# A change to a kernel

A Trainium2 kernel in Tile. Each change is traced through the code before it is run; then its result is given, and at the end why.

## The inputs

From the reference program:

~~~python
D_MODEL = 1024
BATCH = 1
SEQ = 256
DEPTH = 2
HEAD_DIM = 64
Q_BLOCK = 128
NSA_HEADS = 8
NSA_KV_HEADS = 2
CMP_LEN = 32
CMP_STRIDE = 16
CMP_HIDDEN = 256
SLC_LEN = 64
SLC_TOPN = 16
NSA_WINDOW = 512
FORCE_SCORE = 1e4
SB_HEADS = 4
SWA_HEADS = 4
SWA_KV_HEADS = 2
SWA_WINDOW = 128
NUM_BUCKETS = 32
MAX_DISTANCE = 128
N_BIAS_HEADS = NSA_HEADS + SWA_HEADS
D_FF = 2816
NORM_EPS = 1e-6
NEG_INF = -1e30
N_BRANCHES = 3
SPLIT_SIZES = (
    NSA_HEADS * HEAD_DIM,
    NSA_KV_HEADS * HEAD_DIM, NSA_KV_HEADS * HEAD_DIM,
    NSA_KV_HEADS * HEAD_DIM, NSA_KV_HEADS * HEAD_DIM,
    NSA_KV_HEADS * HEAD_DIM, NSA_KV_HEADS * HEAD_DIM,
    3 * NSA_HEADS,
    SB_HEADS * HEAD_DIM, SB_HEADS * HEAD_DIM, SB_HEADS * HEAD_DIM,
    SWA_HEADS * HEAD_DIM, SWA_KV_HEADS * HEAD_DIM, SWA_KV_HEADS * HEAD_DIM,
    N_BRANCHES * D_MODEL,
)
D_IN = sum(SPLIT_SIZES)
SPLIT_POINTS = tuple(int(p) for p in np.cumsum(SPLIT_SIZES)[:-1])
GRID_W = 64
CTX_LEN = 256
EPS = 1e-6
def setup_inputs(seed=0):
    out = dict(first_inputs(seed))
    for name, value in second_inputs(seed + 1).items():
        if name != "x":
            out[name + "_2"] = value
    return out
def setup_inputs(seed=0):
    import zlib
    import numpy as np
    out = dict(_drawn_inputs(seed))
    spreads = {}
    factors = {'ffn1_norm': 3.906,
     'mix_norm': 3.49,
     'nsa_q_norm': 8.0,
     'nsa_k_norm': 8.0,
     'swa_q_norm': 8.0,
     'swa_k_norm': 8.0,
     'swa_sinks': 62.592,
     'ffn2_norm': 4.733,
     'norm_mix_g_2': 4.305,
     'norm_mlp_g_2': 25.041,
     'hy_conv_b_2': 4.547,
     'attn_sink_2': 8.0,
     'final_g_2': 20.576,
     'ret_log_rate_2': 27.712,
     'od_w_in_2': 8.0,
     'od_w_out_2': 8.0}
    for name, (base, spread) in spreads.items():
        noise = np.random.default_rng([zlib.crc32(name.encode()), seed]).standard_normal(out[name].shape)
        drawn = base * np.exp(spread * noise) if base else spread * noise
        out[name] = jnp.asarray(drawn.astype(out[name].dtype))
    for name, factor in factors.items():
        out[name] = (out[name] * factor).astype(out[name].dtype)
    return out
~~~

## The kernel

This version passes the check below. Parts that the changes do not touch are left out, as marked.

~~~python
import math
from contextlib import ExitStack
import numpy as np
import concourse.bacc as bacc
import concourse.bass as bass
import concourse.tile as tile
from concourse import mybir
from concourse.bass_utils import run_bass_kernel_spmd
F32 = mybir.dt.float32
F32R = mybir.dt.float32r
AF = mybir.ActivationFunctionType
ALU = mybir.AluOpType
AX = mybir.AxisListType
PS = bass.MemoryType.PSUM
DRAM = bass.MemoryType.DRAM
D = 1024
S = 256
F1 = 2816
F2 = 4096
# ... lines 20 to 25 stand in the diff
def consts():
    c = {}
    p = np.arange(128)
    c["ident"] = np.eye(128, dtype=np.float32)
    i = np.arange(384)
# ... lines 31 to 48 left out
    t = np.arange(S)
# ... lines 50 to 75 left out
class Net:
# ... lines 77 to 84 left out
        self.tp = pool("tp", 4, space=PS)
# ... lines 86 to 96 left out
    def setup(self):
# ... lines 98 to 100 left out
        self.x = self.act.tile([128, 2, D], F32, name="x")
# ... lines 102 to 108 left out
        ps = self.tp.tile([128, 16], F32, name="tp")
# ... lines 110 to 146 left out
        ps = self.tp.tile([128, 2, 128], F32, name="tp")
# ... lines 148 to 167 left out
    def gain(self, name, l):
        if name == "ffn1_norm":
            return self.v0[:, 8 * l:8 * l + 8]
        r = self.vrow[name] + 8 * l
        return self.va[:, r:r + 8]
    def wtile(self, name, shape):
        own = {"wraw": 4, "whi": 3, "wlo": 3}[name]
        more = self.more.get(name, 0)
# ... lines 176 to 179 left out
        self.more_pool, self.more, self.turn = pool, k, {}
# ... lines 181 to 195 left out
    def gemm(self, lhs, nk, src, c0, cn, nt, k_base=0, mid=None, done=None, skew=(False, False)):
# ... lines 197 to 228 left out
    def gemm_t(self, hT, nk, src, c0, cn, tok, skew=False):
# ... lines 230 to 280 left out
            ps = self.tp.tile([128, 2, 256], F32, name="tp")
# ... lines 282 to 311 left out
                ps = self.tp.tile([128, 2, 256], F32, name="tp")
# ... lines 313 to 322 left out
            ps = self.tp.tile([128, 2, 128], F32, name="tp")
# ... lines 324 to 342 left out
    def residual(self, x, lhs, nk, src, f, nxt=None):
# ... lines 344 to 351 left out
    def ffn(self, x, pre, wg, wu, wd, nxt, hook):
        nc, tc = self.nc, self.tc
        lhs, r = pre[1]()
        with tc.tile_pool(name="ffn", bufs=2) as fp:
# ... lines 356 to 359 left out
            for c0 in range(0, F1, 512):
                cn = min(512, F1 - c0)
                nb = cn // 128
                g = self.gemm(lhs, 8, wg, c0, cn, 2)
                u = self.gemm(lhs, 8, wu, c0, cn, 2)
                for t in range(2):
                    sg = fp.tile([128, 512], F32, name="sg")
                    nc.scalar.activation(sg[:, :cn], g[t][:, :cn], AF.Silu, scale=r[:, t:t + 1])
# ... lines 368 to 370 left out
                    ps = self.tp.tile([128, 4, 128], F32, name="tp")
                    for b in range(nb):
                        nc.tensor.transpose(ps[:, b], av[:, b * 128:b * 128 + 128], self.ident)
                    sl = (slice(None), slice(c0 // 128, c0 // 128 + nb), slice(t * 128, t * 128 + 128))
                    nc.scalar.copy(ahi[sl], ps[:, :nb])
                    nc.vector.tensor_sub(alo[sl], ps[:, :nb], ahi[sl].bitcast(F32))
# ... lines 377 to 384 left out
    def bias_strips(self):
# ... lines 386 to 388 left out
        with self.tc.tile_pool(name="bs", bufs=1) as bp:
# ... lines 390 to 395 left out
            ps = self.tp.tile([128, 512], F32, name="tp")
# ... lines 397 to 400 left out
            nc.gpsimd.dma_start(self.bscratch, once.rearrange("(o h) i -> o (h i)", o=1).to_broadcast([128, 12 * 384]))
    def strip(self, pool, h0):
        t = pool.tile([128, 4, 256], F32, name="strip", bufs=2)
# ... lines 404 to 407 left out
    def head_stats(self, mp, src, n, r):
        nc = self.nc
        ss = self.sm.tile([128, 2, 8], F32, name="hs")
        for t in range(2):
            sq = self.act.tile([128, 8, 64], F32, name="junk", bufs=2)
            nc.scalar.activation(sq[:, :n], src[:, t].rearrange("p (h d) -> p h d", d=64), AF.Square)
            nc.vector.tensor_reduce(ss[:, t, :n], sq[:, :n], axis=AX.X, op=ALU.add)
        ms = self.sm.tile([128, 2, 8], F32, name="hm")
        nc.vector.tensor_scalar(ms[:, :, :n], ss[:, :, :n], 1.0 / 64, EPS, op0=ALU.mult, op1=ALU.add)
        nc.gpsimd.tensor_tensor(r, ms[:, :, :n],
                                self.mhalf[:, :2 * n].rearrange("p (t h) -> p t h", t=2), op=ALU.pow)
    def nat(self, mp, w, c0, cn, lhs, r, name):
# ... lines 420 to 422 left out
        for t in range(2):
            nc.scalar.activation(o[:, t, :cn], acc[t][:, :cn], AF.Copy, scale=r[:, t:t + 1])
        return o[:, :, :cn]
    def normed_q(self, mp, src, n, gain, name):
# ... lines 427 to 430 left out
        nc.vector.tensor_mul(v, v, r[:, :, :n, None].to_broadcast([128, 2, n, 64]))
        qT = mp.tile([128, n // 2, 256], F32, name=name, bufs=1)
        for i in range(0, n // 2, 2):
            ps = self.tp.tile([128, 2, 256], F32, name="tp")
# ... lines 435 to 438 left out
            nc.scalar.activation(qT[:, i:i + 2], ps, AF.Copy, scale=gain)
        return qT
    def normed_k(self, mp, src, name):
# ... lines 442 to 444 left out
        kd = mp.tile([128, 2, 2, 2, 64], F32, name="kdup", bufs=1)
        for j in range(2):
            for t in range(2):
                nc.vector.tensor_mul(kd[:, t, :, j], src[:, t].rearrange("p (g d) -> p g d", d=64),
                                     r[:, t, :2, None].to_broadcast([128, 2, 64]))
        return kd
    def put_halves(self, dst0, dst1, ps, gain):
        nc = self.nc
        nc.scalar.activation(dst0, ps[0:64], AF.Copy, scale=gain[0:64])
# ... lines 454 to 467 stand in the diff
        return hi, lo
    def compress(self, mp, kv1, l, out):
        nc, a = self.nc, self.a
        A = self.act.tile([128, 2, 2, 128], F32, name="junk", bufs=2)
        ide = self.ident.rearrange("p (i two) -> p two i", two=2)
        for kv in range(2):
            ps = self.tp.tile([128, 2, 2, 64], F32, name="tp")
# ... lines 475 to 479 left out
            nc.scalar.copy(A[:, kv].rearrange("p g (t i) -> p g t i", t=2), ps)
        B = mp.tile([128, 16, 2, 2, 16], F32, name="nat", bufs=NAT)
        nc.gpsimd.memset(B, 0.0)
        for j in range(16):
            pos = self.vb[:, 36 + l * 16 + j:37 + l * 16 + j]
            nc.vector.tensor_scalar(B[:, j, :, :, 0:15], A[:, :, :, j:j + 113:8], pos, None, op0=ALU.add)
        hp = self.tp.tile([128, 256], F32, name="tp")
        w2 = mp.tile([128, 2, 2, 64], F32, name="cw2", bufs=1)
        for kv, n in enumerate("kv"):
            nc.gpsimd.dma_start(w2[:, kv], a["nsa_cmp_%s_w2" % n][l].rearrange("(h p) m -> p h m", p=128))
        def part(kv, q):
# ... lines 491 to 493 left out
            for jj in range(4):
                j = q * 4 + jj
                c = 32 * (2 * (j % 2) + kv)
                nc.tensor.matmul(hp[c:c + 32], B[:, j, kv].rearrange("p g n -> p (g n)"), raw[:, jj],
                                 start=j < 2, stop=j >= 14)
        def finish():
            hs = mp.tile([128, 256], F32, name="chs", bufs=1)
            nc.scalar.copy(hs, hp)
            pt = self.tp.tile([128, 2, 2, 32], F32, name="tp")
# ... lines 503 to 505 left out
            nc.scalar.activation(th, pt, AF.Tanh, scale=0.5)
            hid = mp.tile([128, 2, 2, 32], F32, name="chid", bufs=1)
            nc.vector.scalar_tensor_tensor(hid, th, 1.0, pt, op0=ALU.add, op1=ALU.mult)
            po = self.tp.tile([32, 2, 64], F32, name="tp")
# ... lines 510 to 513 left out
            nc.scalar.activation(c, po, AF.Copy, scale=0.5)
# ... lines 515 to 519 left out
            nc.vector.tensor_scalar(ms[:32, :1], ss[:32, :1], 1.0 / 64, EPS, op0=ALU.mult, op1=ALU.add)
            r = self.sm.tile([128, 32], F32, name="rs")
            nc.gpsimd.tensor_tensor(r[:32, :1], ms[:32, :1], self.mhalf[:32, :1], op=ALU.pow)
            kd = mp.tile([32, 2, 64], F32, name="ckd", bufs=1)
            for j in range(2):
                nc.vector.tensor_scalar(kd[:, j], kc, r[:32, 0:1], None, op0=ALU.mult)
            ps = self.tp.tile([128, 2, 16], F32, name="tp")
            nc.tensor.transpose(ps.rearrange("p g n -> p (g n)"), kd.rearrange("p j d -> p (j d)"), self.ident[:32, :32])
            kn = self.va[:, self.vrow["nsa_k_norm"] + l:self.vrow["nsa_k_norm"] + l + 1]
            self.put_halves(self.KC[0:64, :, 0], self.KC[64:128, :, 1], ps, kn)
            out.append(vc)
        return [lambda kv=kv, q=q: part(kv, q) for q in range(4) for kv in range(2)] + [finish]
    def key_tiles(self, kd, dst, gain):
        nc = self.nc
        for g in range(2):
            ps = self.tp.tile([128, 2, 128], F32, name="tp")
# ... lines 536 to 542 stand in the diff
    def nsa(self, mp, t, g, qT, strip, sc, vs, vw, vc, gates, yhi, ylo):
        nc = self.nc
        nk = 128 * (t + 1)
# ... lines 546 to 565 stand in the diff
            nc.tensor.matmul(psc[:, pr], qT[:, 2 * g + pr, tok], self.KC[:, g].rearrange("p h n -> p (h n)"), start=True, stop=True)
        C = mp.tile([128, 4, 16], F32, name="C", bufs=2)
        nc.vector.scalar_tensor_tensor(C, psc.rearrange("p a (h n) -> p (a h) n", n=16), 0.125, sc[:, t], op0=ALU.mult, op1=ALU.add)
        mx = self.sm.tile([128, 12], F32, name="mx")
        nc.vector.tensor_reduce(mx[:, 0:4], C, axis=AX.X, op=ALU.max)
        nc.vector.tensor_reduce(mx[:, 4:12].rearrange("p (h b) -> p h b", b=2), S, axis=AX.X, op=ALU.max)
        nm = self.sm.tile([128, 12], F32, name="nm")
        nc.vector.tensor_scalar(nm, mx, -1.0, None, op0=ALU.mult)
        sm = self.sm.tile([128, 12], F32, name="sme")
        nc.vector.tensor_tensor(C, C, nm[:, 0:4, None].to_broadcast([128, 4, 16]), op=ALU.add)
        nc.scalar.activation(C, C, AF.Exp)
        nc.vector.tensor_reduce(sm[:, 0:4], C, axis=AX.X, op=ALU.add)
        for hl in range(4):
            for b in range(2):
                i = 4 + 2 * hl + b
                nc.scalar.activation(S[:, hl, b], S[:, hl, b], AF.Exp, bias=nm[:, i:i + 1], accum_out=sm[:, i:i + 1])
# ... lines 582 to 586 left out
        pc = self.PC[:, g]
        nc.vector.tensor_mul(pc[:, :, g], C, w[:, 0:4, None].to_broadcast([128, 4, 16]))
        for hl in range(4):
            for b in range(2):
                i = 4 + 2 * hl + b
                nc.vector.tensor_scalar(S[:, hl, b], S[:, hl, b], w[:, i:i + 1], None, op0=ALU.mult)
        PT = mp.tile([128, 2 * nb, 4, 128], F32, name="big", bufs=4)
        per = 4 // (2 * nb)
        for h0 in range(0, 4, per):
            ps = self.tp.tile([128, per, 2 * nb, 128], F32, name="tp")
            for j in range(per):
                for b in range(2):
                    for kb in range(nb):
                        nc.tensor.transpose(ps[:, j, b * nb + kb], S[:, h0 + j, b, kb * 128:kb * 128 + 128], self.ident)
            dst = PT[:, :, h0:h0 + per].rearrange("p b h t -> p h b t")
            if (h0 // per) % 2 == 0:
                nc.scalar.copy(dst, ps)
            else:
                nc.vector.tensor_copy(dst, ps)
        psc = self.tp.tile([32, 4, 128], F32, name="tp")
        for hl in range(4):
            nc.tensor.transpose(psc[:, hl], pc[:, hl].rearrange("p g n -> p (g n)"), self.ident)
        pcT = mp.tile([32, 4, 128], F32, name="pcT", bufs=1)
        nc.scalar.copy(pcT, psc)
        y = self.tp.tile([128, 2, 128], F32, name="tp")
        for e in range(2):
            o = y[64 * e:64 * e + 64]
            nc.tensor.matmul(o, vc, pcT[:, e::2], start=True, stop=False)
            for b, v in ((0, vs), (1, vw)):
                for kb in range(nb):
                    nc.tensor.matmul(o, v[:, kb, g * 64:g * 64 + 64], PT[:, b * nb + kb, e::2], start=False,
                                     stop=b == 1 and kb == nb - 1)
        self.put_split(yhi[:, 2 * g:2 * g + 2, tok], ylo[:, 2 * g:2 * g + 2, tok], y)
    def stick(self, mp, skT, sv, yhi, ylo):
# ... lines 621 to 635 stand in the diff
        nc.scalar.activation(E, E, AF.Ln, bias=1.0)
        nc.vector.scalar_tensor_tensor(E, Z, 0.0, E, op0=ALU.max, op1=ALU.add)
        for pr in range(2):
            h = slice(2 * pr, 2 * pr + 2)
            ps = self.tp.tile([128, 2, 256], F32, name="tp")
            nc.tensor.matmul(ps, self.tri, E[:, h, 0:256], start=True, stop=False)
            nc.tensor.matmul(ps[:, :, 128:256], self.ones, E[:, h, 256:384], start=False, stop=True)
            nc.vector.tensor_sub(Z[:, h, 0:256], Z[:, h, 0:256], ps)
        ps = self.tp.tile([128, 4, 128], F32, name="tp")
        nc.tensor.matmul(ps, self.tri, E[:, :, 256:384], start=True, stop=True)
        nc.vector.tensor_sub(Z[:, :, 256:384], Z[:, :, 256:384], ps)
        nc.scalar.activation(Z, Z, AF.Exp)
        y = self.tp.tile([128, 2, 256], F32, name="tp")
        for pr in range(2):
            for e in range(2):
                h = 2 * pr + e
                o = y[64 * e:64 * e + 64, pr]
                nc.tensor.matmul(o, sv[:, 0, h * 64:h * 64 + 64], Z[:, h, 0:256], start=True, stop=False)
                nc.tensor.matmul(o[:, 128:256], sv[:, 1, h * 64:h * 64 + 64], Z[:, h, 256:384], start=False, stop=True)
        self.put_split(yhi[:, 4:6], ylo[:, 4:6], y)
    def swa(self, mp, t, wqT, strip, wv, sink, yhi, ylo):
        nc = self.nc
        nb = t + 1
# ... lines 659 to 674 stand in the diff
        PT = mp.tile([128, nb, 4, 128], F32, name="big", bufs=4)
        per = 4 // nb
        for h0 in range(0, 4, per):
            ps = self.tp.tile([128, per, nb, 128], F32, name="tp")
            for j in range(per):
                for kb in range(nb):
                    nc.tensor.transpose(ps[:, j, kb], S[:, h0 + j, kb * 128:kb * 128 + 128], self.ident)
            nc.scalar.copy(PT[:, :, h0:h0 + per].rearrange("p b h t -> p h b t"), ps)
        y = self.tp.tile([128, 2, 128], F32, name="tp")
        for pr in range(2):
            for e in range(2):
                for kb in range(nb):
                    nc.tensor.matmul(y[64 * e:64 * e + 64, pr], wv[:, kb, pr * 64:pr * 64 + 64], PT[:, kb, 2 * pr + e],
                                     start=kb == 0, stop=kb == nb - 1)
        self.put_split(yhi[:, 6:8, tok], ylo[:, 6:8, tok], y)
    def softmax_sink(self, S, rows, sink):
        nc = self.nc
        mx = self.sm.tile([128, 4], F32, name="smx")
        nc.vector.tensor_reduce(mx, S, axis=AX.X, op=ALU.max)
        nc.vector.tensor_tensor(mx, mx, sink, op=ALU.max)
        nm = self.sm.tile([128, 4], F32, name="snm")
        nc.vector.tensor_scalar(nm, mx, -1.0, None, op0=ALU.mult)
        sm = self.sm.tile([128, 4], F32, name="ssm")
        for h, row in enumerate(rows):
# ... lines 699 to 705 left out
        return w
    def mixer(self, x, l, pre, nxt):
        nc, tc, a = self.nc, self.tc, self.a
        lhs, r = pre[1]()
        gain = lambda n: self.va[:, self.vrow[n] + l:self.vrow[n] + l + 1]
# ... lines 711 to 723 stand in the diff
            skT = mp.tile([128, 2, 256], F32, name="skT")
            for i in range(2):
                ps = self.tp.tile([128, 2, 256], F32, name="tp")
                for j in range(2):
# ... lines 728 to 742 stand in the diff
            strips = [self.strip(mp, 0), self.strip(mp, 4)]
            sc = mp.tile([128, 2, 2, 4, 16], F32, name="sc")
            nc.gpsimd.memset(sc, NEG)
            for g in range(2):
                nc.vector.tensor_copy(sc[:, g, 0, :, 0:7], strips[g][:, :, 159:256:16])
                nc.vector.tensor_copy(sc[:, g, 1, :, 0:15], strips[g][:, :, 31:256:16])
            q = self.nat(mp, w, 0, 512, lhs, r, "q")
# ... lines 750 to 757 stand in the diff
            nc.vector.tensor_scalar(gates[:, 0, 0], gates[:, 0, 0], self.rowvalid, None, op0=ALU.mult)
            self.drain_fill()
            for g in range(2):
                for t in range(2):
                    self.nsa(mp, t, g, qT, strips[g], sc[:, g], kv1[:, :, 384:512], kv2[:, :, 128:256], vc[0], gates, yhi, ylo)
            bg = {}
            def gate(b, h):
                acc = self.gemm(lhs, 8, w, 2584 + b * 1024 + h * 512, 512, 2)
                g = mp.tile([128, 2, 512], F32, name="nat", bufs=NAT)
                r2 = mp.tile([128, 2], F32, name="rhalf", bufs=2)
                nc.vector.tensor_scalar(r2, r[:, :2], 0.5, None, op0=ALU.mult)
# ... lines 769 to 775 stand in the diff
                acc = self.gemm(lambda kt, t: (yhi[:, kt, t * 128:t * 128 + 128], ylo[:, kt, t * 128:t * 128 + 128]),
                                nk, src, h * 512, 512, 2, k_base=k0)
                g = bg.pop((b, h))
                for t in range(2):
                    m = M[:, t, h * 512:h * 512 + 512]
                    if b == 1:
                        nc.vector.scalar_tensor_tensor(m, g[:, t], 1.0, acc[t], op0=ALU.add, op1=ALU.mult)
                    else:
                        nc.vector.scalar_tensor_tensor(g[:, t], g[:, t], 1.0, acc[t], op0=ALU.add, op1=ALU.mult)
# ... lines 785 to 793 left out
            mhi = mp.tile([128, 8, 256], F32R, name="yhi")
            mlo = mp.tile([128, 8, 256], F32R, name="ylo")
            for h in range(2):
                self.split_T(M, h, None, mhi, mlo)
# ... lines 798 to 802 left out
    def ada_setup(self):
# ... lines 804 to 806 left out
        nc.scalar.activation(th, cv, AF.Tanh, scale=0.5)
        nc.vector.tensor_scalar(th, th, 1.0, 0.5, op0=ALU.add, op1=ALU.mult)
        self.cT = self.const.tile([128, 8, 32], F32, name="cT")
        nc.vector.memset(self.cT, 0.0)
        for tok in range(2):
            nc.vector.tensor_mul(self.cT[:, :, tok], cv[:, tok * 8:tok * 8 + 8], th[:, tok * 8:tok * 8 + 8])
        self.mods = [self.dram.tile([2, 6 * D], F32, name="mods%d" % i) for i in range(2)]
    def ada(self, i, grp):
# ... lines 815 to 817 left out
        def step(kt, hf):
            if kt == 0 and hf == 0:
                st["ps"] = self.tp.tile([128, 512], F32, name="tp")
                st["bias"] = bias = self.ffp.tile([128, 512], F32, name="adab", bufs=1)
                nc.gpsimd.memset(bias, 0.0)
                for c in range(4):
                    n0 = (grp * 4 + c) * 512
                    nc.gpsimd.dma_start(bias[32 * c:32 * c + 2], a["ada_b_2"][i:i + 1, n0:n0 + 512].to_broadcast([2, 512]))
# ... lines 826 to 840 left out
    def mod_columns(self, i):
# ... lines 842 to 844 left out
        ps = self.tp.tile([128, 96], F32, name="tp")
# ... lines 846 to 848 left out
        for kind, n in ((1, "norm_mix_g_2"), (4, "norm_mlp_g_2")):
            r = self.vrow[n] + 8 * i
            for t in range(2):
                nc.vector.scalar_tensor_tensor(m[:, t, kind], m[:, t, kind], 1.0, self.va[:, r:r + 8],
                                               op0=ALU.add, op1=ALU.mult)
        return m
    def mod_row(self, pool, i, tok, kind, name):
        t = pool.tile([128, D], F32, name=name) if pool else name
        self.nc.gpsimd.dma_start(t, self.mods[i][tok:tok + 1, kind * D:kind * D + D].to_broadcast([128, D]))
# ... lines 858 to 863 left out
    def sine(self, pool, arg):
# ... lines 865 to 868 left out
        nc.vector.tensor_scalar(k, k, magic, None, op0=ALU.add)
        nc.vector.tensor_scalar(k, k, -magic, None, op0=ALU.add)
        c1 = 6.28125
        nc.vector.scalar_tensor_tensor(arg, k, -c1, arg, op0=ALU.mult, op1=ALU.add)
        nc.vector.scalar_tensor_tensor(arg, k, -(2 * math.pi - c1), arg, op0=ALU.mult, op1=ALU.add)
# ... lines 874 to 876 left out
    def hyena_filter(self):
# ... lines 878 to 880 left out
        with tc.tile_pool(name="hyf", bufs=1) as hp:
            zT = self.load_to(hp, eng=nc.gpsimd, src=a["c_hyz"], shape=[33, 256], name="hyz")
            tn = self.load_to(hp, eng=nc.gpsimd, src=a["c_hyt"], shape=[128, 2], name="hyt")
            w1 = self.load_to(hp, eng=nc.gpsimd, src=a["hy_w1_2"][0], shape=[33, 64], name="hyw1")
            w2 = self.load_to(hp, eng=nc.gpsimd, src=a["hy_w2_2"][0], shape=[64, 64], name="hyw2")
            w3 = self.load_to(hp, eng=nc.gpsimd, src=a["hy_w3_2"][0], shape=[64, 1024], name="hyw3")
            dec = self.load_to(hp, eng=nc.gpsimd, src=a["hy_decay_2"].rearrange("l two d -> l (two d)").to_broadcast([128, 1024]), shape=[128, 1024], name="hydec")
            dft = self.load_to(hp, eng=nc.gpsimd, src=a["c_dft"].rearrange("(t p) r f -> p t r f", p=128), shape=[128, 2, 2, 256], name="dft")
            prev, w = zT, w1
            for i, b in ((0, 68), (1, 69)):
                ps = self.tp.tile([64, 256], F32, name="tp")
                nc.tensor.matmul(ps, w, prev, start=True, stop=True)
                arg = hp.tile([64, 256], F32, name="hyarg%d" % i)
                nc.vector.tensor_scalar(arg, ps, self.vb[0:64, b:b + 1], self.vb[0:64, 70:71], op0=ALU.add, op1=ALU.mult)
                self.sine(hp, arg)
                prev, w = arg, w2
            nc.scalar.activation(dec, dec, AF.Abs)
            h = hp.tile([128, 2, 2, 512], F32, name="hyh")
            ex = hp.tile([128, 2, 2, 512], F32, name="hyex")
            for t in range(2):
                nc.scalar.activation(ex[:, t].rearrange("p r d -> p (r d)"), dec, AF.Exp, scale=tn[:, t:t + 1])
                for r in range(2):
                    ps = self.tp.tile([128, 512], F32, name="tp")
# ... lines 904 to 907 left out
            ps = self.tp.tile([128, 4], F32, name="tp")
            parts = [(t, r) for t in range(2) for r in range(2)]
            for c in range(4):
                for n, (t, r) in enumerate(parts):
# ... lines 912 to 921 left out
            pr = self.tp.tile([1, 512], F32, name="tp")
            for c in range(4):
                nc.tensor.matmul(pr[:, c * 128:c * 128 + 128], n2[:, c:c + 1], self.ident, start=True, stop=True)
            nc.vector.tensor_add(h[0:1, 0, 0], h[0:1, 0, 0], pr)
# ... lines 926 to 928 left out
            H = hp.tile([128, 2, 2, 512], F32, name="hyh")
            for f in range(2):
                for r in range(2):
                    ps = self.tp.tile([128, 512], F32, name="tp")
                    for t in range(2):
                        nc.tensor.matmul(ps, dft[:, t, r, f * 128:f * 128 + 128], ex[:, t, r], start=t == 0, stop=t == 1)
                    nc.scalar.copy(H[:, f, r], ps)
            nc.gpsimd.dma_start(self.Hd, H)
    def even(self, x, ctx, hT, m, new_hT):
# ... lines 938 to 941 left out
        with tc.tile_pool(name="even", bufs=1) as ep:
            big = lambda: ep.tile([128, 4, 512], F32, name="b8", bufs=5)
            yhi = ep.tile([128, 8, 512], F32R, name="yhi")
            ylo = ep.tile([128, 8, 512], F32R, name="ylo")
            sink = self.load_to(ep, a["attn_sink_2"].to_broadcast([128, 8]), [128, 8], "sink2")
            rope = self.load_to(ep, a["c_rope2"].rearrange("(t p) c f i -> p t c f i", p=128), [128, 2, 2, 2, 16], "rope2")
            band = self.load_to(ep, a["c_band"], [128, 2, 128], "band")
            kv = ep.tile([128, 4, 256], F32, name="kv")
            acc = self.gemm(lhs, 8, w, 2048, 256, 4, skew=(True, False))
            for t in range(4):
                nc.scalar.copy(kv[:, t], acc[t][:, :256])
            q = big()
            acc = self.gemm(lhs, 8, w, 1536, 512, 4)
            for t in range(4):
                nc.scalar.copy(q[:, t], acc[t])
            def rotate(v, nh, t):
                v = v.rearrange("p (h f two i) -> p h f two i", h=nh, f=2, two=2)
                x1, x2 = v[:, :, :, 0], v[:, :, :, 1]
                cos, sin = (rope[:, t, c, None].to_broadcast([128, nh, 2, 16]) for c in range(2))
# ... lines 961 to 966 left out
                nc.vector.tensor_sub(x1, x1, t1)
                nc.vector.tensor_add(x2, x2, t2)
            for t in range(2):
                rotate(kv[:, 2 + t, 0:128], 2, t)
                rotate(q[:, 2 + t], 8, t)
# ... lines 972 to 985 stand in the diff
                for t in range(4):
                    nc.tensor.transpose(ps[:, t * 128:t * 128 + 128], q[:, t, i * 128:i * 128 + 128], self.ident)
                nc.scalar.copy(qT[:, i], ps)
            def attend(t):
                nb = 2 if t < 2 else 4
                nk = 128 * nb
                tok = slice(t * 128, t * 128 + 128)
                o = self.tp.tile([128, 8, 64], F32, name="tp")
                wt = self.sm.tile([128, 8], F32, name="aw")
                for i in range(4):
# ... lines 996 to 1015 stand in the diff
                    nc.vector.tensor_scalar(nm, nm, -1.0, None, op0=ALU.mult)
                    sm = self.sm.tile([128, 2], F32, name="asm")
                    for hp in range(2):
                        nc.scalar.activation(S[:, hp], rows[hp], AF.Exp, bias=nm[:, hp:hp + 1], scale=0.125, accum_out=sm[:, hp:hp + 1])
# ... lines 1020 to 1023 left out
                    PT = ep.tile([128, nb, 2, 128], F32, name="b4", bufs=4)
                    per = 4 // nb
                    for h0 in range(0, 2, per):
                        ps = self.tp.tile([128, per, nb, 128], F32, name="tp")
                        for j in range(per):
                            for kb in range(nb):
                                nc.tensor.transpose(ps[:, j, kb], S[:, h0 + j, kb * 128:kb * 128 + 128], self.ident)
                        dst = PT[:, :, h0:h0 + per].rearrange("p b h t -> p h b t")
                        if h0 == 0:
                            nc.scalar.copy(dst, ps)
                        else:
                            nc.vector.tensor_copy(dst, ps)
                    for e in range(2):
                        for kb in range(nb):
                            nc.tensor.matmul(o[:, 2 * i + e], PT[:, kb, e], kv[:, kb, 128 + g * 64:192 + g * 64],
                                             start=kb == 0, stop=kb == nb - 1)
                nc.vector.reciprocal(wt, wt)
                y = self.act.tile([128, 8, 64], F32, name="junk", bufs=2)
                nc.vector.tensor_mul(y, o, wt[:, :, None].to_broadcast([128, 8, 64]))
                y = y.rearrange("p h d -> p (h d)")
                ps = self.tp.tile([128, 4, 128], F32, name="tp")
                for i in range(4):
                    nc.tensor.transpose(ps[:, i], y[:, i * 128:i * 128 + 128], self.ident)
                self.put_split(yhi[:, 4:8, tok], ylo[:, 4:8, tok], ps)
            def conv(part):
                out = big()
                accs = self.gemm_t(hT, 8, w, part * 512, 512, slice(0, 512))
                for i, acc in enumerate(accs):
# ... lines 1052 to 1054 left out
                    nc.scalar.activation(out[:, i], acc, AF.Identity, scale=tap[1], bias=self.va[:, b:b + 1])
                    o = out[:, i].rearrange("p (s t) -> p s t", s=2)
                    u = acc.rearrange("p (s t) -> p s t", s=2)
                    nc.vector.scalar_tensor_tensor(o[:, :, 1:], u[:, :, :255], tap[0], o[:, :, 1:], op0=ALU.mult, op1=ALU.add)
                    nc.vector.scalar_tensor_tensor(o[:, :, :255], u[:, :, 1:], tap[2], o[:, :, :255], op0=ALU.mult, op1=ALU.add)
# ... lines 1060 to 1067 left out
            for t in range(4):
                ps = self.tp.tile([128, 512], F32, name="tp")
                for i in range(4):
                    nc.tensor.transpose(ps[:, i * 128:i * 128 + 128], z[:, i, t * 128:t * 128 + 128], self.ident)
                nc.scalar.copy(zn[:, t], ps)
# ... lines 1073 to 1075 left out
            both = ep.tile([128, 2, 2, 2, 256], F32, name="b8", bufs=5)
# ... lines 1077 to 1079 left out
            H = self.load_to(ep, self.Hd, [128, 2, 2, 512], "b8", bufs=5)
            for s in range(2):
                Y = []
                for f in range(2):
                    Yf = ep.tile([128, 2, 512], F32, name="b4", bufs=4)
                    Y.append(Yf)
                    zz = []
                    for r in range(2):
# ... lines 1088 to 1090 left out
                        zz.append(ps)
# ... lines 1092 to 1099 left out
                for cp in range(2):
# ... lines 1101 to 1111 left out
                    sl = (slice(None), slice(2 * cp, 2 * cp + 2), slice(s * 256, s * 256 + 256))
                    self.put_split(yhi[sl], ylo[sl], tmp)
            gt = ep.tile([128, 2, D], F32, name="b8", bufs=5)
            ga = [self.mod_row(None, 0, tok, 2, gt[:, tok]) for tok in range(2)]
            ylhs = lambda kt, t: (yhi[:, kt, t * 128:t * 128 + 128], ylo[:, kt, t * 128:t * 128 + 128])
# ... lines 1117 to 1121 left out
    def out_gated(self, x, ctx, lhs, nk, src, rows, pres=None, new_hT=None):
# ... lines 1123 to 1143 left out
    def mlp(self, x, ctx, hT, i, make_pres=None, new_hT=None):
# ... lines 1145 to 1150 left out
        with tc.tile_pool(name="mlp", bufs=1) as mp:
            rows = [self.mod_row(mp, i, tok, 5, "gm%d" % tok) for tok in range(2 if ctx is not None else 1)]
# ... lines 1153 to 1173 left out
    def odd(self, x, hT, m, new_hT):
# ... lines 1175 to 1179 left out
        with tc.tile_pool(name="odd", bufs=1) as op:
            yhi = op.tile([128, 16, 256], F32R, name="yhi")
            ylo = op.tile([128, 16, 256], F32R, name="ylo")
# ... lines 1183 to 1220 left out
                    st = op.tile([128, 512], F32, name="strip", bufs=2)
# ... lines 1222 to 1229 left out
                        ps = self.tp.tile([128, 2, 256], F32, name="tp")
# ... lines 1231 to 1245 left out
                        o = self.tp.tile([128, 512], F32, name="tp")
# ... lines 1247 to 1259 left out
                    ps = self.tp.tile([128, 4, 128], F32, name="tp")
# ... lines 1261 to 1271 left out
    def second(self, x, hT, m0, out):
        nc, tc, a = self.nc, self.tc, self.a
        new_hT = self.new_hT
        with tc.tile_pool(name="h2", bufs=1) as hp:
# ... lines 1276 to 1297 left out
def body(nc, tc, a, out, stage=None):
    with ExitStack() as ctx:
        net = Net(ctx, nc, tc, a)
        x = net.x
        net.hp = ctx.enter_context(tc.tile_pool(name="hp", bufs=1))
        with tc.tile_pool(name="b1", bufs=1) as net.b1:
# ... lines 1304 to 1306 left out
            for l in range(2):
# ... lines 1308 to 1314 left out
                with tc.tile_pool(name="pre", bufs=1) as pp:
# ... lines 1316 to 1348 left out
~~~

## The check

Each version is built for the chip and then run in the instruction-level simulator with its race detector on. The run must end, and the outputs must be finite and agree with the reference within bounds. A version can fail by a data race, a semaphore race, a deadlock, NaN or inf, wrong values, a read of memory that it has not written, or a refusal by the build. The simulator fills memory that was never written with NaN and refuses most reads of bytes that still belong to an earlier tile. Tile gives a tile its slot at its first write; tiles of one tag take their slots in the order in which the code first writes them, while other ready work may be reordered; a deadlock over slots is found when the kernel is built.

## Change 1, to the kernel above

~~~diff
--- before.py
+++ after.py
@@ -20,6 +20,7 @@
 NEG = -1e30
 EPS = 1e-6
 L = 256
+HALF = (slice(0, 64), slice(64, 128))
 NAT = 5
 FFN_MORE = dict(wraw=3, whi=1, wlo=1)
 MIX_MORE = dict(whi=1)
@@ -454,14 +455,16 @@
         nc.vector.tensor_scalar(dst1, ps[64:128], gain[64:128], None, op0=ALU.mult)
     def mixer_consts(self):
         nc = self.nc
-        K = self.hp.tile([128, 4096], F32, name="hB")
-        self.KT = K[:, 0:2048].rearrange("p (g b h k) -> p g b h k", g=2, b=2, h=2)
-        self.KS = K[:, 2048:3072].rearrange("p (g h k) -> p g h k", g=2, h=2)
-        self.SQ = K[:, 3072:4096].rearrange("p (g h k) -> p g h k", g=2, h=2)
         self.KC = self.b1.tile([128, 2, 2, 16], F32, name="KC")
         self.PC = self.b1.tile([128, 2, 4, 2, 16], F32, name="PC")
-        for t in (K, self.KC, self.PC):
+        for t in (self.KC, self.PC):
             nc.gpsimd.memset(t, 0.0)
+    def mixer_tiles(self):
+        K = self.hp.tile([128, 4096], F32, name="hB")
+        self.KT = K[:, 0:1024].rearrange("p (g b k) -> p g b k", g=2, b=2)
+        self.KS = K[:, 1024:1536].rearrange("p (g k) -> p g k", g=2)
+        self.SQ = K[:, 1536:2048].rearrange("p (i k) -> p i k", i=2)
+        return K[:, 2048:4096].rearrange("p (t d) -> p t d", t=2)
     def new_hT(self):
         hi = self.hp.tile([128, 8, 512], F32R, name="hA")
         lo = self.hp.tile([128, 8, 512], F32R, name="hB")
@@ -536,7 +539,10 @@
             for t in range(2):
                 nc.tensor.transpose(ps[:, t], kd[:, t, g].rearrange("p j d -> p (j d)"), self.ident)
             ps = ps.rearrange("p t k -> p (t k)")
-            self.put_halves(dst(0, 64, g, 0), dst(64, 128, g, 1), ps, gain)
+            if g:
+                nc.vector.tensor_scalar(dst(g), ps, gain, None, op0=ALU.mult)
+            else:
+                nc.scalar.activation(dst(g), ps, AF.Copy, scale=gain)
     def put_split(self, hi, lo, src):
         self.nc.scalar.copy(hi, src)
         self.nc.vector.tensor_sub(lo, src, hi.bitcast(F32))
@@ -546,20 +552,23 @@
         nb = t + 1
         tok = slice(t * 128, t * 128 + 128)
         S = mp.tile([128, 4, 2, nk], F32, name="big", bufs=4)
-        for pr in range(2):
-            q = qT[:, 2 * g + pr, tok]
-            if t == 0:
-                ps = self.tp.tile([128, 2, 2, 128], F32, name="tp")
-                nc.tensor.matmul(ps, q, self.KT[:, g, :, :, 0:128], start=True, stop=True)
+        if t == 0:
+            ps = [self.tp.tile([128, 2, 2, 128], F32, name="tp") for _ in HALF]
+            for pr in range(2):
+                for hp, e in enumerate(HALF):
+                    nc.tensor.matmul(ps[hp][:, pr], qT[e, 2 * g + pr, tok], self.KT[e, g, :, 0:128], start=True, stop=True)
+            for hp in range(2):
                 for b in range(2):
-                    nc.vector.scalar_tensor_tensor(S[:, 2 * pr:2 * pr + 2, b], ps[:, :, b], 0.125, strip[:, 2 * pr:2 * pr + 2, 128:256],
+                    nc.vector.scalar_tensor_tensor(S[:, hp::2, b], ps[hp][:, :, b], 0.125, strip[:, hp::2, 128:256],
                                                    op0=ALU.mult, op1=ALU.add)
-            else:
+        else:
+            for pr in range(2):
+                ps = [self.tp.tile([128, 2, 256], F32, name="tp") for _ in HALF]
+                for hp, e in enumerate(HALF):
+                    nc.tensor.matmul(ps[hp], qT[e, 2 * g + pr, tok], self.KT[e, g], start=True, stop=True)
                 for hp in range(2):
-                    ps = self.tp.tile([128, 2, 256], F32, name="tp")
-                    nc.tensor.matmul(ps, q, self.KT[:, g, hp], start=True, stop=True)
                     hl = 2 * pr + hp
-                    nc.vector.scalar_tensor_tensor(S[:, hl], ps, 0.125, strip[:, hl:hl + 1, 0:256].to_broadcast([128, 2, 256]),
+                    nc.vector.scalar_tensor_tensor(S[:, hl], ps[hp], 0.125, strip[:, hl:hl + 1, 0:256].to_broadcast([128, 2, 256]),
                                                    op0=ALU.mult, op1=ALU.add)
         psc = self.tp.tile([128, 2, 32], F32, name="tp")
         for pr in range(2):
@@ -621,15 +630,19 @@
         nc = self.nc
         Z = mp.tile([128, 4, 384], F32, name="big", bufs=4)
         neg = self.sbneg[:, None, :].to_broadcast([128, 2, 128])
+        pa = [self.tp.tile([128, 2, 256], F32, name="tp") for _ in HALF]
+        pb = [self.tp.tile([128, 2, 128], F32, name="tp") for _ in HALF]
         for pr in range(2):
-            z = Z[:, 2 * pr:2 * pr + 2]
-            ps = self.tp.tile([128, 2, 256], F32, name="tp")
-            nc.tensor.matmul(ps, skT[:, pr, 0:128], self.SQ[:, pr], start=True, stop=True)
-            nc.vector.tensor_add(z[:, :, 0:128], ps[:, :, 0:128], neg)
-            nc.scalar.copy(z[:, :, 128:256], ps[:, :, 128:256])
-            ps = self.tp.tile([128, 2, 128], F32, name="tp")
-            nc.tensor.matmul(ps, skT[:, pr, 128:256], self.SQ[:, pr, :, 128:256], start=True, stop=True)
-            nc.vector.tensor_add(z[:, :, 256:384], ps, neg)
+            for hp, e in enumerate(HALF):
+                nc.tensor.matmul(pa[hp][:, pr], skT[e, pr, 0:128], self.SQ[e, pr], start=True, stop=True)
+        for pr in range(2):
+            for hp, e in enumerate(HALF):
+                nc.tensor.matmul(pb[hp][:, pr], skT[e, pr, 128:256], self.SQ[e, pr, 128:256], start=True, stop=True)
+        for hp in range(2):
+            z = Z[:, hp::2]
+            nc.vector.tensor_add(z[:, :, 0:128], pa[hp][:, :, 0:128], neg)
+            nc.scalar.copy(z[:, :, 128:256], pa[hp][:, :, 128:256])
+            nc.vector.tensor_add(z[:, :, 256:384], pb[hp], neg)
         E = mp.tile([128, 4, 384], F32, name="big", bufs=4)
         nc.scalar.activation(E, Z, AF.Abs)
         nc.scalar.activation(E, E, AF.Exp, scale=-1.0)
@@ -659,16 +672,12 @@
         nk = 128 * nb
         tok = slice(t * 128, t * 128 + 128)
         S = mp.tile([128, 4, nk], F32, name="big", bufs=4)
-        if t == 0:
-            ps = self.tp.tile([128, 4, 128], F32, name="tp")
-            for pr in range(2):
-                nc.tensor.matmul(ps[:, 2 * pr:2 * pr + 2], wqT[:, pr, tok], self.KS[:, pr, :, 0:128], start=True, stop=True)
-            nc.vector.scalar_tensor_tensor(S, ps, 0.125, strip[:, :, 128:256], op0=ALU.mult, op1=ALU.add)
-        else:
-            for pr in range(2):
-                ps = self.tp.tile([128, 2, 256], F32, name="tp")
-                nc.tensor.matmul(ps, wqT[:, pr, tok], self.KS[:, pr], start=True, stop=True)
-                nc.vector.scalar_tensor_tensor(S[:, 2 * pr:2 * pr + 2], ps, 0.125, strip[:, 2 * pr:2 * pr + 2], op0=ALU.mult, op1=ALU.add)
+        ps = [self.tp.tile([128, 2, nk], F32, name="tp") for _ in HALF]
+        for pr in range(2):
+            for hp, e in enumerate(HALF):
+                nc.tensor.matmul(ps[hp][:, pr], wqT[e, pr, tok], self.KS[e, pr, 0:nk], start=True, stop=True)
+        for hp in range(2):
+            nc.vector.scalar_tensor_tensor(S[:, hp::2], ps[hp], 0.125, strip[:, hp::2, 256 - nk:256], op0=ALU.mult, op1=ALU.add)
         w = self.softmax_sink(S, [S[:, h] for h in range(4)], sink)
         for h in range(4):
             nc.vector.tensor_scalar(S[:, h], S[:, h], w[:, h:h + 1], None, op0=ALU.mult)
@@ -711,13 +720,14 @@
         w = a["w_in"][l]
         with tc.tile_pool(name="mix", bufs=1) as mp:
             self.more_weights(mp, **MIX_MORE)
+            M = self.mixer_tiles()
             sink = mp.tile([128, 4], F32, name="sink")
             nc.sync.dma_start(sink, a["swa_sinks"][l:l + 1].to_broadcast([128, 4]))
             yhi = mp.tile([128, 8, 256], F32R, name="yhi")
             ylo = mp.tile([128, 8, 256], F32R, name="ylo")
             kv1 = self.nat(mp, w, 512, 512, lhs, r, "kv1")
             kd = self.normed_k(mp, kv1[:, :, 256:384], "kd")
-            self.key_tiles(kd, lambda p0, p1, g, hp: self.KT[p0:p1, g, hp, 0], gain("nsa_k_norm"))
+            self.key_tiles(kd, lambda g: self.KT[:, g, 0], gain("nsa_k_norm"))
             vc = []
             self.fill, self.every = self.compress(mp, kv1, l, vc), 2
             sqk = self.nat(mp, w, 1304, 512, lhs, r, "sqk")
@@ -728,15 +738,15 @@
                     for t in range(2):
                         nc.tensor.transpose(ps[:, j, t * 128:t * 128 + 128], sqk[:, t, i * 256 + j * 128:i * 256 + j * 128 + 128], self.ident)
                 if i == 0:
-                    nc.scalar.copy(self.SQ[0:64, :, 0], ps[0:64])
-                    nc.vector.tensor_copy(self.SQ[64:128, :, 1], ps[64:128])
+                    nc.vector.tensor_copy(self.SQ, ps)
                 else:
                     nc.scalar.activation(skT, ps, AF.Copy, scale=0.125)
             svq = self.nat(mp, w, 1816, 512, lhs, r, "svq")
+            self.stick(mp, skT, svq[:, :, 0:256], yhi, ylo)
             wqT = self.normed_q(mp, svq[:, :, 256:512], 4, gain("swa_q_norm"), "wqT")
             wkv = self.nat(mp, w, 2328, 256, lhs, r, "wkv")
             kd = self.normed_k(mp, wkv[:, :, 0:128], "kd")
-            self.key_tiles(kd, lambda p0, p1, g, hp: self.KS[p0:p1, g, hp], gain("swa_k_norm"))
+            self.key_tiles(kd, lambda g: self.KS[:, g], gain("swa_k_norm"))
             ws = self.strip(mp, 8)
             for t in range(2):
                 self.swa(mp, t, wqT, ws, wkv[:, :, 128:256], sink, yhi, ylo)
@@ -750,8 +760,7 @@
             qT = self.normed_q(mp, q, 8, gain("nsa_q_norm"), "qT")
             kv2 = self.nat(mp, w, 1024, 280, lhs, r, "kv2")
             kd = self.normed_k(mp, kv2[:, :, 0:128], "kd")
-            self.key_tiles(kd, lambda p0, p1, g, hp: self.KT[p0:p1, g, hp, 1], gain("nsa_k_norm"))
-            self.stick(mp, skT, svq[:, :, 0:256], yhi, ylo)
+            self.key_tiles(kd, lambda g: self.KT[:, g, 1], gain("nsa_k_norm"))
             gates = mp.tile([128, 2, 3, 8], F32, name="gates")
             nc.scalar.activation(gates.rearrange("p t b h -> p t (b h)"), kv2[:, :, 256:280], AF.Tanh, scale=0.5)
             nc.vector.tensor_scalar(gates, gates, 1.0, 0.5, op0=ALU.add, op1=ALU.mult)
@@ -769,7 +778,6 @@
                 for t in range(2):
                     nc.scalar.activation(g[:, t], acc[t], AF.Tanh, scale=r2[:, t:t + 1])
                 bg[b, h] = g
-            M = mp.tile([128, 2, D], F32, name="M")
             ups = ((a["w_up_nsa"][l], 0, 4), (a["w_up_sb"][l], 4, 2), (a["w_up_swa"][l], 6, 2))
             def merge(b, h):
                 src, k0, nk = ups[b]
@@ -972,14 +980,12 @@
             kd = ep.tile([128, 4, 2, 2, 64], F32, name="b4", bufs=4)
             for t in range(4):
                 nc.vector.tensor_copy(kd[:, t], kv[:, t, 0:128].rearrange("p (g one d) -> p g one d", g=2, one=1).to_broadcast([128, 2, 2, 64]))
-            KA = ep.tile([128, 2, 2, 512], F32, name="KA")
-            nc.gpsimd.memset(KA, 0.0)
+            KA = ep.tile([128, 2, 512], F32, name="KA")
             for g in range(2):
                 ps = self.tp.tile([128, 512], F32, name="tp")
                 for t in range(4):
                     nc.tensor.transpose(ps[:, t * 128:t * 128 + 128], kd[:, t, g].rearrange("p j d -> p (j d)"), self.ident)
-                nc.scalar.copy(KA[0:64, g, 0], ps[0:64])
-                nc.vector.tensor_copy(KA[64:128, g, 1], ps[64:128])
+                (nc.vector.tensor_copy if g else nc.scalar.copy)(KA[:, g], ps)
             qT = big()
             for i in range(4):
                 ps = self.tp.tile([128, 512], F32, name="tp")
@@ -996,20 +1002,14 @@
                     g = i // 2
                     S = ep.tile([128, 2, nk], F32, name="b4", bufs=4)
                     mx = self.sm.tile([128, 2], F32, name="amx")
-                    if nb == 2:
-                        ps = self.tp.tile([128, 2, 256], F32, name="tp")
-                        nc.tensor.matmul(ps, qT[:, i, tok], KA[:, g, :, 0:256], start=True, stop=True)
-                        nc.vector.tensor_reduce(mx, ps, axis=AX.X, op=ALU.max)
-                        rows = [ps[:, 0], ps[:, 1]]
-                    else:
-                        rows = []
-                        for hp in range(2):
-                            ps = self.tp.tile([128, 512], F32, name="tp")
-                            nc.tensor.matmul(ps, qT[:, i, tok], KA[:, g, hp], start=True, stop=True)
+                    rows = [self.tp.tile([128, nk], F32, name="tp") for _ in HALF]
+                    for hp, e in enumerate(HALF):
+                        nc.tensor.matmul(rows[hp], qT[e, i, tok], KA[e, g, 0:nk], start=True, stop=True)
+                    for hp, ps in enumerate(rows):
+                        if t >= 2:
                             blk = ps[:, 384:512] if t == 2 else ps[:, 256:384]
                             nc.vector.tensor_add(blk, blk, band[:, t - 2])
-                            nc.vector.tensor_reduce(mx[:, hp:hp + 1], ps, axis=AX.X, op=ALU.max)
-                            rows.append(ps)
+                        nc.vector.tensor_reduce(mx[:, hp:hp + 1], ps, axis=AX.X, op=ALU.max)
                     sk = sink[:, 2 * i:2 * i + 2]
                     nm = self.sm.tile([128, 2], F32, name="anm")
                     nc.vector.scalar_tensor_tensor(nm, mx, 0.125, sk, op0=ALU.mult, op1=ALU.max)
~~~

### Trace

1. The hunks in order.
- `HALF`: two partition slices, 0:64 and 64:128.
- `mixer_consts` / `mixer_tiles`: tile `K` (tag `hB`, pool `hp`) moves into each mixer call and loses its memset. KT is columns 0:1024, KS 1024:1536, SQ 1536:2048, and M is 2048:4096.
- `key_tiles`: one full-partition write per g.
- `nsa`: 64-row matmuls into two `tp` tiles.
- `stick`: four `tp` tiles `pa`, `pb`.
- `swa`: two `tp` tiles [128,2,nk].
- `mixer`: M from `K`, new `dst` lambdas, SQ copied whole, `stick` moved earlier, old `M` tile removed.
- `even`: `KA` [128,2,512], no memset.
- `attend`: `rows` is two `tp` tiles.

2. Is `K` read before it is written, now that the memset is gone? `K` is a new tile on every mixer call. `KT[:, g, 0]` is written by the first `key_tiles` and `KT[:, g, 1]` by the third, for g = 0, 1, each [128,256]. Both calls precede the `nsa` loop. KS is written by the second call, ahead of `swa`. `tensor_copy(self.SQ, ps)` fills [128,2,256] at i = 0, ahead of the moved `stick`. For M, `b == 1` writes `m` without reading it. The order of the `merge` calls is left out and the diff does not alter it. M's view is 2048 columns, [128,2,1024], the same shape as the old tile. `KA[:, g]` gets all 128 partitions and 512 columns. Every printed read has a writer ahead of it.

3. Does `hB` run out of slots? Pool `hp` has bufs=1. K of layer 0 is last read through M in `split_T(M, h, None, mhi, mlo)`. K of layer 1 is first written in the next mixer, after that release. The `lo` tile of `new_hT`, [128,8,512] × 4 B = 16 KiB, matches K's 4096 × 4 B. It already had to follow K, which lived through both layers. Where `new_hT` is called is left out. K's life now runs a little later, to `split_T`, which depends on nothing in the second network in the printed lines. SBUF use falls by 8 KiB in `mix` and 4 KiB in `even`.

4. Are 64-row matmuls legal and safe on banks? Both operands use the same slice `e`, so they start together at partition 0 or 64, and the output starts at 0. The Trainium skill, "TensorE: Matmul & The Clock Gate", states that the tile row must match the operands' start partition, one of 0/32/64/96; that holds. The Trainium skill, "PSUM — Partial Sum Buffer", warns that writes from different row tiles into one bank collide. Each half writes its own tile `ps[hp]`, `pa[hp]`, `pb[hp]` or `rows[hp]`, and two live tiles hold different banks. Sizes are at most 512 fp32: 2·2·128, 2·256, nk = 512. Two `start=True` matmuls in one bank (pr = 0, 1) clear only bits and nothing accumulates afterwards, so pr = 0's data stays.

5. Do the four `tp` slots suffice? It depends on what else is live.
- `compress` makes `hp` under tag `tp`, first written by `part(0,0)` and released after `finish`. `self.fill, self.every = ..., 2` hands out 9 steps, apparently one per two weight steps of later gemms. The lines that pop them are left out.
- The moved `stick` first writes pa0, pa1, pb0, pb1. If `hp` is still live, three slots remain and pb1 must wait.
- pa0 is released after `tensor_add(z[:, :, 0:128], pa[0]...)` and `scalar.copy`. These depend only on the pa0 matmuls, `neg` and Z's slot. The scheduler can therefore place them ahead of the pb1 matmul, and pb1 takes pa0's slot.
- Z takes one of four `big` slots, and no other `big` tile is live that early.
- The later tiles in `stick` are used one after another, so no cycle forms even with `hp` live.

6. The same count elsewhere. In `attend`, `o` is live from its first value matmul on, `rows` adds two, and the transpose tile is at most the fourth. It needs S, which needs both Exp reads, after which `rows` are free. The old nb = 4 branch held the same two. In `nsa` at t = 1, pr = 0 takes two slots and pr = 1 takes two, each freed by its own vector read; `drain_fill` has run by then. `swa` holds two. A long-lived `ada` tile `st["ps"]` would take one more, still leaving room in `nsa` and `swa`; when it is live is left out.

7. `nsa` indices, t = 0. `ps[hp][:, pr]` has shape [128,2,128] and `KT[e, g, :, 0:128]` is [64, b, 128], so the tile is [pr, b, k]. `ps[hp][:, :, b]` is [pr, k], and `S[:, hp::2, b]` covers heads hp and hp+2, that is 2·pr+hp. `strip[:, hp::2, 128:256]` picks the same heads. The old layout was (g, head, branch), written as `KT[p0:p1, g, hp, branch]`. Its `ps[:, :, b]` was [head, k], with head hp nonzero only on half hp. The new product over half hp alone gives the same sum, because the rows it leaves out were zero in the old key tile. At t = 1, `KT[e, g]` is [64,2,256] into `S[:, hl]` with hl = 2·pr+hp. For g = 1, pr = 1 the query is `qT[e, 3]`, the last index of four.

8. `key_tiles` gain. The old code used `gain[0:64]` and `gain[64:128]`; the new code applies the whole [128,1] column, the same per-partition values. The vector form has one PSUM input and an SBUF pointer scalar, both starting at partition 0, and writes fp32 to SBUF, which is legal.

9. `stick` values. `pa[hp][:, pr]` is keys 0:128 of head 2·pr+hp against 256 queries. `pb` is keys 128:256 against queries 128:256. `z = Z[:, hp::2]` is indexed by pr, which matches. On `pa[hp]`, the vector and scalar engines read one bank; Tile's bank tracking serialises two engines within one tile. The move is safe for inputs: `skT`, SQ and `svq[:, :, 0:256]` are written just above. `normed_q` alters only columns 256:512. `svq` is released earlier, which eases the `nat` slots. `yhi[:, 4:6]` is disjoint from the other writers.

10. `swa` and `attend` values. `256 - nk` is 128 at t = 0 and 0 at t = 1, reproducing both old strip slices. `KS[e, pr, 0:nk]` uses pr as the kv group, as the value matmul does. In `attend`, nb = 4 exactly when t ≥ 2, so the band add has the old condition. `mx[:, 0:1]` and `mx[:, 1:2]` are both written before `nm` reads them. `rows[hp]` is [128,nk], matching `S[:, hp]`.

11. Weighing. No printed line yields a fault. The riskiest new access is the pair of concurrent row-tile matmuls, closed by `[self.tp.tile(...) for _ in HALF]`, which gives each half its own bank. Next comes the four-tile demand in `stick` beside a possibly live `hp`. It is closed by pa0's readers not depending on pb1; if it failed, it would be a slot deadlock at build. The version is expected to pass.

Verdict before the run: it passes the check (chance of passing: 77 in 100).

### Result

The version passed the check.

## Why change 1 passed

A near version failed with a data race:

~~~text
PsumBankConflict: PSUM bank conflict (core 0): PE WRITE(tp_2169) and the earlier PE WRITE(tp_2169) both use PSUM bank 6, partitions 0-31, and nothing orders them: the earlier instruction is PE instruction #1173 and engine PE is only synchronized with PE instructions through #1127. PSUM collision: two Tensor Engine matmuls from different row tiles (stationary operands at SBUF partitions 0 and 64, tiling mode 64x128) write the same PSUM bank quadrant (partitions 0-127 and 0-127) without ordering. The PE array runs different row tiles of one tiling mode concurrently; on trn2 this is NRT error 1004 (PSUM_COLLISION) at 4 or more fp32 columns per matmul and silently wrong sums at 1-2 columns.
[cut]
~~~

From that version to this one (the hunks that bear on the fault; one other is left out):

~~~diff
--- before.py
+++ after.py
@@ -552,21 +553,21 @@
         tok = slice(t * 128, t * 128 + 128)
         S = mp.tile([128, 4, 2, nk], F32, name="big", bufs=4)
-        for pr in range(2):
-            q = qT[:, 2 * g + pr, tok]
-            if t == 0:
-                ps = self.tp.tile([128, 2, 2, 128], F32, name="tp")
+        if t == 0:
+            ps = [self.tp.tile([128, 2, 2, 128], F32, name="tp") for _ in HALF]
+            for pr in range(2):
+                for hp, e in enumerate(HALF):
+                    nc.tensor.matmul(ps[hp][:, pr], qT[e, 2 * g + pr, tok], self.KT[e, g, :, 0:128], start=True, stop=True)
+            for hp in range(2):
+                for b in range(2):
+                    nc.vector.scalar_tensor_tensor(S[:, hp::2, b], ps[hp][:, :, b], 0.125, strip[:, hp::2, 128:256],
+                                                   op0=ALU.mult, op1=ALU.add)
+        else:
+            for pr in range(2):
+                ps = [self.tp.tile([128, 2, 256], F32, name="tp") for _ in HALF]
+                for hp, e in enumerate(HALF):
+                    nc.tensor.matmul(ps[hp], qT[e, 2 * g + pr, tok], self.KT[e, g], start=True, stop=True)
                 for hp in range(2):
-                    e = slice(64 * hp, 64 * hp + 64)
-                    nc.tensor.matmul(ps[:, hp], q[e], self.KT[e, g, :, 0:128], start=True, stop=True)
-                for b in range(2):
-                    nc.vector.scalar_tensor_tensor(S[:, 2 * pr:2 * pr + 2, b], ps[:, :, b], 0.125, strip[:, 2 * pr:2 * pr + 2, 128:256],
-                                                   op0=ALU.mult, op1=ALU.add)
-            else:
-                for hp in range(2):
-                    ps = self.tp.tile([128, 2, 256], F32, name="tp")
-                    e = slice(64 * hp, 64 * hp + 64)
-                    nc.tensor.matmul(ps, q[e], self.KT[e, g], start=True, stop=True)
                     hl = 2 * pr + hp
-                    nc.vector.scalar_tensor_tensor(S[:, hl], ps, 0.125, strip[:, hl:hl + 1, 0:256].to_broadcast([128, 2, 256]),
+                    nc.vector.scalar_tensor_tensor(S[:, hl], ps[hp], 0.125, strip[:, hl:hl + 1, 0:256].to_broadcast([128, 2, 256]),
                                                    op0=ALU.mult, op1=ALU.add)
         psc = self.tp.tile([128, 2, 32], F32, name="tp")
@@ -630,17 +631,17 @@
         Z = mp.tile([128, 4, 384], F32, name="big", bufs=4)
         neg = self.sbneg[:, None, :].to_broadcast([128, 2, 128])
+        pa = [self.tp.tile([128, 2, 256], F32, name="tp") for _ in HALF]
+        pb = [self.tp.tile([128, 2, 128], F32, name="tp") for _ in HALF]
         for pr in range(2):
-            z = Z[:, 2 * pr:2 * pr + 2]
-            ps = self.tp.tile([128, 2, 256], F32, name="tp")
-            for hp in range(2):
-                e = slice(64 * hp, 64 * hp + 64)
-                nc.tensor.matmul(ps[:, hp], skT[e, pr, 0:128], self.SQ[e, pr], start=True, stop=True)
-            nc.vector.tensor_add(z[:, :, 0:128], ps[:, :, 0:128], neg)
-            nc.scalar.copy(z[:, :, 128:256], ps[:, :, 128:256])
-            ps = self.tp.tile([128, 2, 128], F32, name="tp")
-            for hp in range(2):
-                e = slice(64 * hp, 64 * hp + 64)
-                nc.tensor.matmul(ps[:, hp], skT[e, pr, 128:256], self.SQ[e, pr, 128:256], start=True, stop=True)
-            nc.vector.tensor_add(z[:, :, 256:384], ps, neg)
+            for hp, e in enumerate(HALF):
+                nc.tensor.matmul(pa[hp][:, pr], skT[e, pr, 0:128], self.SQ[e, pr], start=True, stop=True)
+        for pr in range(2):
+            for hp, e in enumerate(HALF):
+                nc.tensor.matmul(pb[hp][:, pr], skT[e, pr, 128:256], self.SQ[e, pr, 128:256], start=True, stop=True)
+        for hp in range(2):
+            z = Z[:, hp::2]
+            nc.vector.tensor_add(z[:, :, 0:128], pa[hp][:, :, 0:128], neg)
+            nc.scalar.copy(z[:, :, 128:256], pa[hp][:, :, 128:256])
+            nc.vector.tensor_add(z[:, :, 256:384], pb[hp], neg)
         E = mp.tile([128, 4, 384], F32, name="big", bufs=4)
         nc.scalar.activation(E, Z, AF.Abs)
@@ -672,18 +673,10 @@
         tok = slice(t * 128, t * 128 + 128)
         S = mp.tile([128, 4, nk], F32, name="big", bufs=4)
-        if t == 0:
-            ps = self.tp.tile([128, 4, 128], F32, name="tp")
-            for pr in range(2):
-                for hp in range(2):
-                    e = slice(64 * hp, 64 * hp + 64)
-                    nc.tensor.matmul(ps[:, 2 * pr + hp], wqT[e, pr, tok], self.KS[e, pr, 0:128], start=True, stop=True)
-            nc.vector.scalar_tensor_tensor(S, ps, 0.125, strip[:, :, 128:256], op0=ALU.mult, op1=ALU.add)
-        else:
-            for pr in range(2):
-                ps = self.tp.tile([128, 2, 256], F32, name="tp")
-                for hp in range(2):
-                    e = slice(64 * hp, 64 * hp + 64)
-                    nc.tensor.matmul(ps[:, hp], wqT[e, pr, tok], self.KS[e, pr], start=True, stop=True)
-                nc.vector.scalar_tensor_tensor(S[:, 2 * pr:2 * pr + 2], ps, 0.125, strip[:, 2 * pr:2 * pr + 2], op0=ALU.mult, op1=ALU.add)
+        ps = [self.tp.tile([128, 2, nk], F32, name="tp") for _ in HALF]
+        for pr in range(2):
+            for hp, e in enumerate(HALF):
+                nc.tensor.matmul(ps[hp][:, pr], wqT[e, pr, tok], self.KS[e, pr, 0:nk], start=True, stop=True)
+        for hp in range(2):
+            nc.vector.scalar_tensor_tensor(S[:, hp::2], ps[hp], 0.125, strip[:, hp::2, 256 - nk:256], op0=ALU.mult, op1=ALU.add)
         w = self.softmax_sink(S, [S[:, h] for h in range(4)], sink)
         for h in range(4):
@@ -1010,21 +1003,12 @@
                     S = ep.tile([128, 2, nk], F32, name="b4", bufs=4)
                     mx = self.sm.tile([128, 2], F32, name="amx")
-                    if nb == 2:
-                        ps = self.tp.tile([128, 2, 256], F32, name="tp")
-                        for hp in range(2):
-                            e = slice(64 * hp, 64 * hp + 64)
-                            nc.tensor.matmul(ps[:, hp], qT[e, i, tok], KA[e, g, 0:256], start=True, stop=True)
-                        nc.vector.tensor_reduce(mx, ps, axis=AX.X, op=ALU.max)
-                        rows = [ps[:, 0], ps[:, 1]]
-                    else:
-                        rows = []
-                        for hp in range(2):
-                            ps = self.tp.tile([128, 512], F32, name="tp")
-                            e = slice(64 * hp, 64 * hp + 64)
-                            nc.tensor.matmul(ps, qT[e, i, tok], KA[e, g], start=True, stop=True)
+                    rows = [self.tp.tile([128, nk], F32, name="tp") for _ in HALF]
+                    for hp, e in enumerate(HALF):
+                        nc.tensor.matmul(rows[hp], qT[e, i, tok], KA[e, g, 0:nk], start=True, stop=True)
+                    for hp, ps in enumerate(rows):
+                        if t >= 2:
                             blk = ps[:, 384:512] if t == 2 else ps[:, 256:384]
                             nc.vector.tensor_add(blk, blk, band[:, t - 2])
-                            nc.vector.tensor_reduce(mx[:, hp:hp + 1], ps, axis=AX.X, op=ALU.max)
-                            rows.append(ps)
+                        nc.vector.tensor_reduce(mx[:, hp:hp + 1], ps, axis=AX.X, op=ALU.max)
                     sk = sink[:, 2 * i:2 * i + 2]
                     nm = self.sm.tile([128, 2], F32, name="anm")
~~~

The change replaces 128-row score matmuls over zero-padded keys (zero-padded queries `SQ` in `stick`) with 64-row matmuls on partitions 0:64 and 64:128, which are two row tiles of the PE array. The Trainium skill, "PSUM — Partial Sum Buffer", states that different row tiles must not write one bank at once and that software has to keep them apart. The near version's message gives the same rule.

The near version wrote both halves into one tile, as in `nc.tensor.matmul(ps[:, hp], skT[e, pr, 0:128], self.SQ[e, pr], ...)`. The message matches that: both writes name `tp_2169`, bank 6, with stationary operands at partitions 0 and 64 and nothing ordering them. It does not name the function. The pair is likely the one in `stick`, the first such code in `mixer`. `nsa` at t = 0, `swa` and `attend` at nb = 2 had the same form.

The passing version allocates `[self.tp.tile(...) for _ in HALF]` and indexes the tile by `hp`: `ps[hp]`, `pa[hp]`, `pb[hp]`, `rows[hp]`. Matmuls that share a tile share `e`, so each bank has one row tile while the tile is live. The readers follow with `S[:, hp::2]` and `Z[:, hp::2]`, which is head 2·pr+hp. The chip was not run.

The trace in hindsight. Step 4 decided it: one `tp` tile per half, the line the near version lacked.

Step 6 is false in "It needs S, which needs both Exp reads". At nb = 4, `per = 4 // nb` is 1, so the h0 = 0 tile reads `S[:, 0]` alone, from one Exp. The count `o` + two `rows` + one transpose tile is still at most 4.

Steps 2 (`merge` order), 3 (`new_hT` and `mixer_consts` calls), 5 (popping of `self.fill`), 6 (`ada` lifetime) and 9 (body of `normed_q`) rested on left-out lines. The pass settles for this check that `hB` and `tp` slots do not deadlock and that no unwritten part of `K` or `KA` is read.

To carry over. When a 128-row matmul is split into matmuls on partitions 0:64 and 64:128, check that each half writes its own PSUM tile, or that the two are ordered; disjoint columns of one tile of at most 2 KiB per partition are still one bank. Then recount the pool's live tiles and the head index that the readers use.
